# A change to a kernel

A Trainium2 kernel in raw Bass. Each change is traced through the code before it is run; then its result is given, and at the end why.

## The inputs

From the reference program:

~~~python
D_MODEL = 1024
BATCH = 1
SEQ = 128
DEPTH = 2
DEC_BATCH = 1
DEC_SEQ = 512
PAST_LEN = 128
GRID_W = 64
N_MIXERS = 2
RET_HEADS = 4
RET_DK = 256
RET_DV = 512
RET_CHUNK = 128
MLA_HEADS = 8
MLA_Q_RANK = 512
MLA_KV_RANK = 256
MLA_NOPE = 128
MLA_ROPE = 64
MLA_V = 128
ROPE_BASE = 10000.0
ATTN_BLOCK = 128
N_EXPERTS = 16
N_GROUPS = 4
EXPERTS_PER_GROUP = N_EXPERTS // N_GROUPS
TOP_K = 2
GROUP_SCORE_K = 2
EXPERT_FF = 256
EPS = 1e-6
kernel_name = "hybrid_retention_mla_moe_diffusion_step"
F32 = jnp.float32
~~~

The reference program's inputs, by name, type and shape:

~~~text
x_prompt: float32 [1, 128, 1024]
x_sample: float32 [1, 512, 1024]
state_ret_fwd: float32 [1, 1, 4, 256, 512]
state_ret_bwd: float32 [1, 1, 4, 256, 512]
cache_mla_ckv: float32 [1, 1, 128, 256]
cache_mla_kpe: float32 [1, 1, 128, 64]
c: float32 [1, 1024]
c_ctx: float32 [1024]
w_ada: float32 [2, 1024, 6144]
b_ada: float32 [2, 6144]
norm1: float32 [2, 1024]
norm2: float32 [2, 1024]
norm_final: float32 [1024]
ret_w_in: float32 [1, 1024, 8192]
ret_decay: float32 [1, 2, 4]
ret_gn: float32 [1, 2, 2048]
ret_w_out: float32 [1, 2048, 1024]
mla_w_in: float32 [1, 1024, 832]
mla_q_norm: float32 [1, 512]
mla_kv_norm: float32 [1, 256]
mla_w_uq: float32 [1, 512, 1536]
mla_w_uk: float32 [1, 256, 8, 128]
mla_w_uv: float32 [1, 256, 8, 128]
mla_w_o: float32 [1, 1024, 1024]
w_router: float32 [1024, 16]
router_bias: float32 [16]
moe_w_gate: float32 [2, 16, 1024, 256]
moe_w_up: float32 [2, 16, 1024, 256]
moe_w_down: float32 [2, 16, 256, 1024]
~~~

## The kernel

This version passes the check below. Parts that the changes do not touch are left out, as marked.

~~~python
from contextlib import ExitStack
import numpy as np
import concourse.bass as bass
from concourse import mybir
F32 = mybir.dt.float32
I32 = mybir.dt.int32
ALU = mybir.AluOpType
ACT = mybir.ActivationFunctionType
AX = mybir.AxisListType
P = 128
D = 1024
KT = D // P
TS = 512
T = 640
NT = T // P
PT = NT - 1
EPS = 1e-6
RH, DK, DV = 4, 256, 512
MH, NOPE, ROPE, QR, KVR, VD = 8, 128, 64, 512, 256, 128
NE, NG, FF = 16, 4, 256
BIG = 1e30
CAP = T
# ... lines 23 to 33 left out
PRE_ORDER = [(kind, c) for c in range(PRE_CHUNKS) for kind in ("part", "sum")]
PRE_SLOTS = (2, 3, 4, 1)
PRE = len(PRE_ORDER)
PROD = {name: i + 1 for i, name in enumerate(("P1", "PR", "P2", "P6", "P5", "P7", "P4", "P3"))}
# ... lines 38 to 50 stand in the diff
T_BANK = {0: (4, 6, 0, 2, 4), 2: (0, 0, 0, 0, 0)}
R_BANK = (2, 6)
ST_BANK = (3, 7)
# ... lines 54 to 59 left out
def gate_prod(h, name):
    return h * 32 + (17 + GPROD.index(name))
def gate_add(h, name):
    return h * 32 + (23 + GADDS.index(name))
# ... lines 64 to 76 left out
        self.start, self.per, self.first = self.base + self.n * self.step, per, first
# ... lines 78 to 81 left out
class Step:
    def __init__(self, reg, per, u):
# ... lines 84 to 87 left out
        self.half = reg * (per // 2) + u // 2
# ... lines 89 to 99 left out
def build(nc, a, out):
    ctx = ExitStack()
    with ctx:
        def sb(name, shape, dt=F32):
            return ctx.enter_context(nc.sbuf_tensor(name, shape, dt))
        sems = {}
        def S(name):
            if name not in sems:
                sems[name] = ctx.enter_context(nc.semaphore(name))
            return sems[name]
        x = sb("x", [P, NT, D])
        wr = sb("wr", [P, 5 * 4096 + KT * T])
        arena = sb("arena", [P, ARENA])
        ident = sb("ident", [P, P])
        ones = sb("ones", [P, P])
        before = sb("before", [P, P])
# ... lines 116 to 118 left out
        vt2 = sb("vt2", [P, 20])
        mod = sb("mod", [P, 2, 48, 2])
        mod_rows = sb("mod_rows", [96, P])
# ... lines 122 to 129 stand in the diff
        idx16 = sb("idx16", [P, NE])
        idx16p = sb("idx16p", [P, NE])
        ebase = sb("ebase", [P, NE])
# ... lines 133 to 135 left out
        half = sb("half", [P, 1])
# ... lines 137 to 165 left out
        bank = [PSUM[:, i, :] for i in range(8)]
# ... lines 167 to 182 left out
        R = carve([("mask", 1024), ("qdec", 1024), ("q", 1280), ("k", 1280), ("v", 2560), ("sg", 1024),
# ... lines 184 to 203 left out
        T2 = R["sg"]
        p1, u2, u3 = R["qd"], R["kd"], R["t1"]
        X = {"A11": hT[:, 0:4, 0:256], "A12": hT[:, 4:8, 0:256], "A21": hT[:, 0:4, 256:512], "A22": hT[:, 4:8, 256:512],
             "S1": XS[:, 0], "S2": XS[:, 1], "S3": XS[:, 2], "S4": XS[:, 3]}
        X_OF = {"P1": "A11", "P2": "A12", "P3": "S4", "P4": "A22", "P5": "S1", "P6": "S2", "P7": "S3"}
        W_OF = {"P1": "B11", "P2": "B21", "P3": "B22", "P4": "T4", "P5": "T1", "P6": "T2", "P7": "T3"}
        def w_blocks(f, slot):
            if f == 0:
                w = ring(slot).rearrange("p (k c j n) -> p k c j n", k=KT, c=2, j=2)
                b11, b12, b21, b22 = w[:, 0:4, :, 0, :], w[:, 0:4, :, 1, :], w[:, 4:8, :, 0, :], w[:, 4:8, :, 1, :]
                t2 = T2.rearrange("p (k c n) -> p k c n", k=4, c=2)
            else:
                w = ring8(slot)
                b11, b12, b21, b22 = w[:, 0:4, 0:256], w[:, 0:4, 256:512], w[:, 4:8, 0:256], w[:, 4:8, 256:512]
                t2 = T2.rearrange("p (k n) -> p k n", k=4)
            return {"B11": b11, "B12": b12, "B21": b21, "B22": b22, "T1": b11, "T2": t2, "T3": b12, "T4": b21}
# ... lines 220 to 225 left out
        GBUF = {"C22_0": yy[:, 2, :], "C22_1": yy[:, 3, :], "C11_0": yy[:, 0, :], "C11_1": yy[:, 1, :],
                "C21_0": late[:, 0, :], "C12_0": late[:, 1, :], "C21_1": sg[:, 0, :], "C12_1": sg[:, 1, :],
                "PR_0": yy[:, 4, :], "PR_1": sg[:, 1, :]}
        GBUF |= {"p1_0": GBUF["C22_0"], "p1_1": GBUF["C22_1"], "u2_0": GBUF["C12_0"], "u2_1": GBUF["C12_1"],
                 "u3_0": GBUF["C21_0"], "u3_1": GBUF["C21_1"]}
# ... lines 231 to 236 left out
        M = carve([("rows", 6144), ("rt", 1200), ("h2", 2048), ("xg", 2048), ("xgT", 2048),
                   ("act", 512), ("actT", 512), ("ysb", 2048), ("gate2", 1024), ("last", 1024)])
        rows = M["rows"].rearrange("p (g c d) -> p g c d", g=3, c=2)
        rt = [M["rt"][:, 80 * i:80 * i + 80].rearrange("p (t e) -> p t e", t=NT) for i in range(12)]
        last_tok = M["h2"][:, 0:T]
        s_T = M["rt"][:, 0:T]
# ... lines 243 to 248 stand in the diff
        xg = M["xg"].rearrange("p (b d) -> p b d", b=2)
        xgT = M["xgT"].rearrange("p (b k n) -> p b k n", b=2, k=KT)
        h2T = xgT
        gact = M["act"].rearrange("p (b f) -> p b f", b=2)
        gactT = M["actT"].rearrange("p (b j n) -> p b j n", b=2, j=2)
        ysb = M["ysb"].rearrange("p (b d) -> p b d", b=2)
        gate2 = M["gate2"]
        fin_row = M["last"]
        fin = M["xgT"].rearrange("p (b d) -> p b d", b=2)
# ... lines 258 to 281 left out
        junk = {0: R["v"][:, 0:D], 1: wr[:, 12288:12288 + D], 2: A["cqT"][:, 0:D], 3: wr[:, 16896:16896 + D], 4: M["h2"][:, D:2 * D]}
# ... lines 283 to 318 left out
        def tile_cols(t):
            return slice(t * P, (t + 1) * P)
# ... lines 321 to 327 left out
        def overflow(eng, l):
# ... lines 329 to 334 left out
            with eng.If(r > BLK):
                if who == "pool":
# ... lines 337 to 341 left out
                    eng.dma_start(gate_d[l][0:T, :].rearrange("(t p) e -> p t e", p=P), gate_dense).then_inc(S(f"ov_set{l}"), 16)
                    eng.dma_start(h2d[l][T:T + P, :], xg[:, 0, :]).then_inc(S(f"ov_set{l}"), 16)
                    eng.dma_start(gate_d[l][T:T + P, :], gate_dense[:, 0, :]).then_inc(S(f"ov_set{l}"), 16)
# ... lines 345 to 353 left out
                with eng.Fori(0, NE) as e:
                    with eng.Fori(0, nb) as b:
# ... lines 356 to 400 left out
                        if who == "dve":
                            eng.wait_ge(S(f"ov_pe{l}"), n * 4 + 1)
                            nc.vector.tensor_copy(xgT[:, 0].rearrange("p k n -> p (k n)"), banks(0, 2)).then_inc(S(f"ov_ev{l}"), 1)
# ... lines 404 to 424 left out
        def _(sp):
# ... lines 426 to 446 left out
            def head_loads(h):
                first = isinstance(h, int)
                if not first:
                    sp.wait_ge(S("ada_done"), slices_done(h) - 1)
                    sp.wait_ge(S("st_mm"), gate_prod(h, "P6_1") - 32)
                for off in (0, RH * DK):
# ... lines 453 to 459 left out
                for s, off in ((1, 2 * RH * DK), (2, 2 * RH * DK + RH * DV), (3, 2 * RH * DK + 2 * RH * DV)):
# ... lines 461 to 464 left out
                    if s == 2 and not first:
                        sp.wait_ge(S("st_mm"), gate_prod(h, "P4_0") - 32)
                    if s == 3 and not first:
                        sp.wait_ge(S("st_mm"), gate_prod(h, "P3_0") - 32)
                    at = off + h * DV
                    load(s, ring8(s), w_ret[:, :, at:at + DV] if first else w_ret[:, :, bass.ds(at, DV)])
                if first:
                    sp.wait_ge(S("st_mm"), prod_no(h, 0, "P3"))
                    load_slice(0, 1, 0, SLOTS_FIRST[0])
                    sp.wait_ge(S("st_mm"), prod_no(h, 1, "P3"))
# ... lines 475 to 478 left out
                else:
                    at = 2 * RH * DK + h * DV
                    sp.wait_ge(S("st_mm"), prod_no(h, 0, "P3"))
                    load(0, ring8(0), w_ret[:, :, bass.ds(at, DV)])
                    sp.wait_ge(S("op_done"), h * 10)
                    load_slice(1, h - 1, 0, SLOTS_LOOP[0])
                    sp.wait_ge(S("st_mm"), gate_prod(h, "P6_1"))
                    load_slice(1, h - 1, 1, SLOTS_LOOP[1])
                    sp.wait_ge(S("ada_done"), slices_done(h) + 1)
                    load_slice(1, h - 1, 2, SLOTS_LOOP[2])
                    sp.wait_ge(S("ada_done"), slices_done(h) + 3)
                    load_slice(1, h - 1, 3, SLOTS_LOOP[3])
            head_loads(0)
# ... lines 492 to 497 left out
            with sp.Fori(1, RH) as h:
                head_loads(h)
            sp.wait_ge(S("st_mm"), 32 * RH)
            load(4, ring(4).rearrange("p (j n) -> p j n", j=4), w_out[:, 12:16, :])
            def moe_loads(l):
# ... lines 503 to 507 left out
                if l == 0:
                    sp.wait_ge(S("st_mm"), 32 * RH)
                    sp.wait_ge(S("ln_done"), 10 * RH)
                    sp.wait_ge(S("S_saved"), 32 * RH)
# ... lines 512 to 530 left out
                if l == 0:
                    sp.wait_ge(S("op_done"), 10 * RH)
# ... lines 533 to 558 left out
            sp.wait_ge(S("op_done"), 10 * RH + NT)
# ... lines 560 to 595 left out
        def _(pool):
            g = nc.gpsimd
            g.memset(ident[:], 0.0).then_inc(S("gset"), 1)
            g.memset(ones[:], 1.0).then_inc(S("gset"), 1)
            g.memset(before[:], 1.0).then_inc(S("gset"), 1)
            g.memset(half[:], -0.5).then_inc(S("gset"), 1)
# ... lines 602 to 625 left out
            g.iota(no_token[:], pattern=[[1, P]], base=T, channel_multiplier=0).then_inc(S("gset"), 1)
# ... lines 627 to 635 left out
            def rstd(n):
                for t in range(NT):
# ... lines 638 to 641 left out
                    g.tensor_tensor(rs[:, t:t + 1], rs[:, t:t + 1], half[:], ALU.pow).then_inc(S("rstd"), 1)
            rstd(0)
            def head(h, per):
                def qdec_mul(u):
                    t, r = STEPS[u + 2]
                    pool.wait_ge(S("set_a"), 18)
                    if u == 0:
                        pool.wait_ge(S("st_a"), copy_no(h, 1, "C11"))
                        pool.wait_ge(S("st_d"), add_no(h, 1, "C12"))
# ... lines 651 to 709 left out
            for t in range(NT):
# ... lines 711 to 715 left out
                g.tensor_tensor(rv[:, 0:1], rv[:, 0:1], half[:], ALU.pow).then_inc(S("lat_rstd"), 1)
                g.tensor_tensor(rv[:, 1:2], rv[:, 1:2], half[:], ALU.pow).then_inc(S("lat_rstd"), 1)
# ... lines 718 to 720 left out
        def _(pe):
            mmul, tpose = nc.tensor.matmul, nc.tensor.transpose
# ... lines 723 to 726 left out
            tpose(bank[7][:, P:P + 20], vraw2[:], ident[0:20, 0:20]).then_inc(S("rows_T"), 1)
# ... lines 728 to 747 left out
            def panel_T(b, panels_before):
                pe.wait_ge(S("ada_act"), panels_before * 2 + 1)
                for m in range(4):
                    mm = tpose(bank[b][:, tile_cols(m)], stage[:, tile_cols(m)], ident[:])
                mm.then_inc(S("ada_T"), 1)
            def chunk_sum(part, j):
                pre_bank_free(j)
                pe.wait_ge(S("proj_evac"), part + 1)
                for m in range(4):
                    mm = mmul(bank[j % 4][:, 2 * m:2 * m + 2], stage[:, tile_cols(m)], pick2, start=True, stop=True)
                mm.then_inc(S("proj_done"), 1)
            def norm_T(n, src, tiles=range(NT)):
                reuse = 4 if n == 0 else 1
                for t in tiles:
# ... lines 762 to 765 left out
                    for k in range(KT):
                        mm = tpose(banks(T_BANK[n][t], 2)[:, tile_cols(k)], src[:, t % 2, tile_cols(k)], ident[:])
                    mm.then_inc(S("tr"), 1)
            def h2_T(l, t):
# ... lines 770 to 774 left out
                for k in range(KT):
                    mm = tpose(banks(0, 2)[:, tile_cols(k)], h2b[:, t % 4, tile_cols(k)], ident[:])
                mm.then_inc(S("tr"), 1)
            def router(l, t):
# ... lines 779 to 783 left out
                elif l == 0:
                    pe.wait_ge(S("ada_act"), 10)
                for i in range(2):
                    for g in range(4):
                        k = 2 * g + i
                        mm = mmul(bank[ST_BANK[l]][32 * g:32 * g + 32, 0:P], w_rt[:, NE * k:NE * k + 32], h2T[:, t % 2, k, :],
# ... lines 790 to 797 stand in the diff
            for j, (kind, c) in enumerate(PRE_ORDER):
                if kind == "part":
                    chunk(j, PRE_SLOTS[c])
# ... lines 801 to 807 left out
            def out_proj(h, slot):
                def y_T(t):
# ... lines 810 to 817 left out
                    for j in range(4):
                        mm = tpose(bank[4 + t % 2][:, tile_cols(j)], yy[:, t, tile_cols(j)], ident[:])
                    mm.then_inc(S("yt_done"), 1)
                y_T(0)
                for t in range(NT):
# ... lines 823 to 828 left out
                    for hf in range(2):
                        if t:
                            pe.wait_ge(S("op_evac"), h * 10 - 10 + 2 * t + hf - 1)
                        for j in range(4):
                            mm = mmul(bank[6 + hf][:], yT[:, t % 2, j, :],
# ... lines 834 to 836 left out
                    if isinstance(h, int):
                        if t == 1:
                            pe.wait_ge(S("st_d"), 32 * RH + 4)
# ... lines 840 to 844 left out
            def products(h, f, slot):
                first = isinstance(h, int)
                B = w_blocks(f, slot)
                def product(name, start):
# ... lines 849 to 856 left out
                    mm.then_inc(S("st_mm"), 1)
                if f:
                    pe.wait_ge(S("st_a"), copy_no(h, 0, "C11"))
                elif not first:
                    pe.wait_ge(S("st_d"), h * 32 + 4)
                product("P1", True)
                if f:
                    pe.wait_ge(S("st_d"), add_no(h, 0, "C21"))
# ... lines 865 to 872 left out
                mm.then_inc(S("st_mm"), 1)
                pe.wait_ge(S("st_a"), copy_no(h, f, "p1"))
                product("P2", False)
                if f == 0 and not first:
                    pe.wait_ge(S("ada_act"), h * 2 + 2)
                pe.wait_ge(S("st_d"), add_no(h, f, "T2"))
                product("P6", True)
                product("P5", True)
                pe.wait_ge(S("st_d"), add_no(h, f, "u2"))
# ... lines 882 to 884 left out
                pe.wait_ge(S("st_d"), add_no(h, f, "C22"))
                product("P3", False)
            def gate_product(h, name):
                W = gate_w(isinstance(h, int))
                p, tile = name.split("_")
# ... lines 890 to 892 left out
                elif name == "P1_1":
                    pe.wait_ge(S("st_d"), add_no(h, 1, "C12"))
# ... lines 895 to 898 left out
                elif name == "P6_0":
                    pe.wait_ge(S("st_a"), gate_copy(h, "PR_1"))
                    pe.wait_ge(S("st_d"), gate_add(h, "T2"))
                elif p == "P7":
                    pe.wait_ge(S("st_d"), gate_add(h, "u2_" + tile))
                elif name == "P6_1":
                    pe.wait_ge(S("st_d"), gate_add(h, "u3_0"))
                elif p == "P5":
                    pe.wait_ge(S("st_a"), gate_copy(h, "C11_" + tile))
                elif name == "P4_1":
                    pe.wait_ge(S("st_a"), gate_copy(h, "PR_0"))
                    pe.wait_ge(S("st_d"), gate_add(h, "T4"))
                elif p == "P3":
                    pe.wait_ge(S("st_d"), gate_add(h, "C22_" + tile))
                elif name == "P4_0":
                    pe.wait_ge(S("st_d"), gate_add(h, "C21_1"))
# ... lines 915 to 923 left out
                mm.then_inc(S("st_mm"), 1)
            def head(h):
# ... lines 926 to 936 left out
                pe.wait_ge(S("st_d"), add_no(h, 0, "C12"))
# ... lines 938 to 959 left out
                gate_product(h, "PR_0")
                gate_product(h, "PR_1")
                if first:
                    slice_of(7, 2, 0)
                else:
                    pe.wait_ge(S("op_evac"), h * 10)
                for i, (t, r) in enumerate(STEPS):
# ... lines 967 to 969 left out
                    mm = mmul(bank[5][:], attm[:, r, t, :], vv[:, t, :], start=True, stop=not latent)
                    if latent:
# ... lines 972 to 976 left out
                        for j in range(2):
                            mm = mmul(bank[5][:], qd[:, u % 2, j, :], St[:, r, j, :], start=False, stop=(j == 1))
                    mm.then_inc(S("o_done"), 1)
                    if u >= 0:
                        if u == 0 and first:
                            pe.wait_ge(S("ada_act"), 2)
# ... lines 983 to 985 left out
                        for j in range(2):
                            mm = mmul(bank[6 + j][:], kd[:, u % 2, tile_cols(j)], vv[:, STATES[u][0], :], start=True, stop=True)
# ... lines 988 to 990 left out
                    for name in AFTER_STEP.get(i, ()):
# ... lines 992 to 994 left out
                    if first and i == 1:
                        panel_T(7, 0)
                    if i in slices:
# ... lines 998 to 1004 stand in the diff
                tpose(bank[4][0:96, 0:P], mod[:, l].rearrange("p m c -> p (m c)"), ident[:]).then_inc(S("rows_T"), 1)
            head(0)
            pe.wait_ge(S("kd_ready"), NSS)
            rows_T(0)
            per = (4, 4, 1, 1, 0)
            with pe.Fori(1, RH) as h:
                for f, n in zip(full, per):
                    f.enter(h, 1, n)
                head(h)
            for f in full:
                f.leave(RH)
# ... lines 1016 to 1026 stand in the diff
                mmul(bank[5][:, 0:NT * NE], before[:], flat, start=True, stop=False)
                for j in range(NT - 1):
# ... lines 1029 to 1039 stand in the diff
                    pe.wait_ge(S("xd"), l * NE + e.n)
                    for k in range(KT):
                        mm = tpose(banks(0, 2)[:, tile_cols(k)], xg[:, e.par, tile_cols(k)], ident[:])
                    mm.then_inc(S("tr_done"), 1)
                def gate_up(e):
# ... lines 1045 to 1048 left out
                    for k in range(KT):
                        mm = mmul(bank[2][:], xgT[:, e.par, k, :], expert_w(e.buf)[0][:, k].rearrange("p g f -> p (g f)"),
                                  start=(k == 0), stop=(k == KT - 1))
                    mm.then_inc(S("gu_done"), 1)
                def act_T(e):
                    pe.wait_ge(S("act"), l * NE + e.n + 1)
                    pe.wait_ge(S("actT"), l * NE + e.n)
                    for j in range(2):
                        mm = tpose(bank[3][:, tile_cols(j)], gact[:, e.par, tile_cols(j)], ident[:])
                    mm.then_inc(S("at_done"), 1)
                def down(e):
                    pe.wait_ge(S("actT"), l * NE + e.n + 1)
                    if not (isinstance(e.n, int) and e.n < 2):
                        pe.wait_ge(S("yd"), l * NE + e.n - 1)
                    for hf in range(2):
                        for j in range(2):
# ... lines 1065 to 1070 stand in the diff
                overflow(pe, l)
                pe.wait_ge(S("yd"), l * NE + NE)
                pe.wait_ge(S("pick2_set"), l + 4)
                for t in range(NT):
                    if t >= 3:
                        pe.wait_ge(S("x_add"), 10 * RH + l * NT + t - 2)
                    b0 = (4, 6, 2, 4, 6)[t]
                    for hf in range(2):
                        mm = mmul(bank[b0 + hf][:], last_tok[:, tile_cols(t)], ysb[:, 1, hf * 512:hf * 512 + 512],
# ... lines 1080 to 1097 left out
            def lat_T(t):
# ... lines 1099 to 1106 left out
                if t < NT:
                    for j in range(4):
                        tpose(bank[b0][:, tile_cols(j)], cqn[:, t % 2, tile_cols(j)], ident[:])
# ... lines 1110 to 1112 left out
                tpose(bank[b0 + 1][:, tile_cols(2)], kp, ident[:]).then_inc(S("lat_tr"), 1)
            def latent(t):
                pe.wait_ge(S("hTa"), 2 * NT + t + 1)
                pe.wait_ge(S("hTd"), 2 * NT + t + 1)
                if t == 0:
                    pe.wait_ge(S("mw_in"), 32)
                    pe.wait_ge(S("x_add"), 10 * RH + NT)
# ... lines 1120 to 1149 left out
            def head_proj(h):
# ... lines 1151 to 1168 left out
                else:
                    run(bank[7][:, 0:128], qn, lambda k: cqT[:, k, TS:T], 4).then_inc(S("hp_done"), 1)
# ... lines 1171 to 1255 left out
        def _(act):
# ... lines 1257 to 1275 left out
            A_(vt1[:], bank[7][:, 0:P], ACT.Copy).then_inc(S("set_a"), 1)
            A_(vt2[:], bank[7][:, P:P + 20], ACT.Copy).then_inc(S("set_a"), 1)
            def square(n, t):
                if n == 0:
                    act.wait_ge(S(f"x_back{t}"), 16)
                elif n == 1:
                    act.wait_ge(S("x_add"), 10 * RH - 10 + 2 * t + 2)
                elif n == 3:
                    act.wait_ge(S("mx_add"), 2 * t + 2)
                else:
                    act.wait_ge(S("x_add"), 10 * RH + (n // 2 - 1) * NT + t + 1)
# ... lines 1287 to 1289 left out
            def chunk_stage(n):
                act.wait_ge(S("proj_done"), n + 1)
                A_(stage[:], bank[n % 4], ACT.Copy).then_inc(S("proj_evac"), 1)
# ... lines 1293 to 1301 left out
            def panel_stage(b, slices):
                act.wait_ge(S("ada_done"), slices)
                A_(stage[:], bank[b], ACT.Copy).then_inc(S("ada_act"), 1)
            def panel_evac(b, l, panel, panels_before):
# ... lines 1306 to 1308 left out
                A_(dst.rearrange("p (g m) c -> p g m c", g=4), src, ACT.Copy).then_inc(S("ada_act"), 1)
# ... lines 1310 to 1319 left out
            def h2_evac(l, t):
# ... lines 1321 to 1323 left out
                A_(h2T[:, t % 2, 0:4, :].rearrange("p k n -> p (k n)"), bank[0], ACT.Copy).then_inc(S("hTa"), 1)
            def router_copy(l, t):
                act.wait_ge(S("router_mm"), l * NT + t + 1)
                A_(s_T[:, tile_cols(t)], bank[ST_BANK[l]][:, 0:P], ACT.Copy).then_inc(S("rt_copied"), 1)
# ... lines 1328 to 1332 left out
            def y_evac(h, t):
# ... lines 1334 to 1336 left out
                A_(yT[:, t % 2].rearrange("p j n -> p (j n)"), bank[4 + t % 2], ACT.Copy).then_inc(S("yt_evac"), 1)
            def product_copies(h, f):
                act.wait_ge(S("st_mm"), prod_no(h, f, "P1"))
                if f:
                    act.wait_ge(S("st_d"), add_no(h, 0, "u3"))
                A_(p1, bank[BANK_OF["P1"]], ACT.Copy).then_inc(S("st_a"), 1)
                act.wait_ge(S("st_mm"), prod_no(h, f, "PR"))
                if f == 0:
                    dst, src = qk4[:, :, :, TS:T], bank[3].rearrange("p (c j n) -> p c j n", c=2, j=2)
                else:
                    dst, src = vv[:, PT, :], bank[3]
                A_(dst, src, ACT.Copy).then_inc(S("st_a"), 1)
                act.wait_ge(S("st_mm"), prod_no(h, f, "P2"))
                A_(result(f, 0, 0), pair(bank[BANK_OF["P2"]]), ACT.Copy).then_inc(S("st_a"), 1)
            def gate_silu(h, name):
                p, tile = name.split("_")
                if p in ("PR", "C11"):
                    src = name if p == "PR" else "P2_" + tile
                    act.wait_ge(S("st_mm"), gate_prod(h, src))
                    A_(GBUF[name], bank[GBANK[src]], ACT.Silu).then_inc(S("st_a"), 1)
                else:
                    act.wait_ge(S("st_d"), gate_add(h, name))
# ... lines 1359 to 1364 stand in the diff
                else:
                    act.wait_ge(S("S_saved"), h * 32)
                    act.wait_ge(S("ln_done"), h * 10)
                for r in range(2):
# ... lines 1369 to 1375 stand in the diff
                product_copies(h, 1)
                for name in ("P1_0", "P1_1"):
                    act.wait_ge(S("st_mm"), gate_prod(h, name))
                    A_(GBUF["p" + name[1:]], bank[GBANK[name]], ACT.Copy).then_inc(S("st_a"), 1)
# ... lines 1380 to 1394 left out
            def rows_evac(l):
# ... lines 1396 to 1398 left out
                A_(mod_rows[:], bank[4][0:96, 0:P], ACT.Copy).then_inc(S("set_a"), 1)
            head(0)
            rows_evac(0)
            with act.Fori(1, RH) as h:
                head(h)
            act.wait_ge(S("S_saved"), 32 * RH)
            y_evac(RH, 0)
            y_evac(RH, 1)
            for t in range(NT):
# ... lines 1408 to 1411 left out
                    router_copy(0, t - 2)
                if t + 2 < NT:
                    y_evac(RH, t + 2)
# ... lines 1415 to 1424 stand in the diff
                        act.wait_ge(S("gu_done"), l * NE + e.n - 1)
                    A_(xgT[:, e.par, 0:4, :].rearrange("p k n -> p (k n)"), bank[0], ACT.Copy).then_inc(S("xa"), 1)
                def silu(e):
                    act.wait_ge(S("gu_done"), l * NE + e.n + 1)
                    A_(gact[:, e.par, :], bank[2][:, 0:FF], ACT.Silu).then_inc(S("silu"), 1)
                def actT_evac(e):
                    act.wait_ge(S("at_done"), l * NE + e.n + 1)
                    A_(gactT[:, e.par].rearrange("p j n -> p (j n)"), bank[3][:, 0:FF], ACT.Copy).then_inc(S("actT"), 1)
# ... lines 1433 to 1447 left out
            def normalise(t):
# ... lines 1449 to 1451 left out
                A_(xn[1][:, t % 2, :], x[:, t, :], ACT.Copy, scale=rs[:, t:t + 1]).then_inc(S("used"), 1)
            def lat_evac(t):
                act.wait_ge(S("lat_tr"), t + 1)
                for j in range(4):
                    ins = A_(cqT[:, j, tile_cols(t)], bank[2][:, tile_cols(j)], ACT.Copy, scale=vt2[:, 16 + j:17 + j])
# ... lines 1457 to 1480 left out
            for kt in range(6):
                act.wait_ge(S("v_done"), 2 * kt + 1)
                A_(V[:, kt, 0:512], bank[4 + (2 * kt) % 4], ACT.Copy).then_inc(S("va"), 1)
            SCALE = (NOPE + ROPE) ** -0.5
            def head_evac(h):
                act.wait_ge(S("hp_done"), h.n * 4 + 1)
                A_(qnT[:, h.par, 0:TS], bank[1], ACT.Copy).then_inc(S("hp_a"), 1)
                act.wait_ge(S("hp_done"), h.n * 4 + 3)
                A_(knT[:, h.par, 0:512], bank[3], ACT.Copy).then_inc(S("hp_a"), 1)
# ... lines 1490 to 1497 left out
            def probT_evac(h, t):
# ... lines 1499 to 1503 left out
                A_(prT[:, gp].rearrange("p k n -> p (k n)")[:, 0:w], banks(4, 2)[:, 0:w], ACT.Copy).then_inc(S("pt_a"), 1)
# ... lines 1505 to 1521 left out
            def oT_evac(t):
# ... lines 1523 to 1525 left out
                A_(oTb[:, t % 2, 0:4, :].rearrange("p k n -> p (k n)"), bank[2], ACT.Copy).then_inc(S("oTa"), 1)
# ... lines 1527 to 1540 left out
        def _(dve):
# ... lines 1542 to 1551 left out
            def mod_rest(l, lo):
                if lo < 48:
                    m = mod[:, l, lo:48, :]
                    ch.link(v.tensor_tensor(m, m, cols2(vt1[:, 48 * l + lo:48 * l + 48], 48 - lo), ALU.add))
                m = mod[:, l, 32:40, :]
                v.scalar_tensor_tensor(out=m, in0=m, scalar=1.0, in1=cols2(vt2[:, 8 * l:8 * l + 8], 8),
                                       op0=ALU.add, op1=ALU.mult).then_inc(S("modB"), 1)
            def h_evac(n, l, t):
# ... lines 1560 to 1563 left out
                for k in range(4):
                    ins = v.tensor_scalar(hT[:, 4 + k, tile_cols(t)], src[:, tile_cols(k)], a1[:, l, 4 + k, c:c + 1],
# ... lines 1566 to 1587 left out
                if t >= 2:
                    dve.wait_ge(S("router_mm"), l * NT + t - 1)
                v.tensor_copy(h2T[:, t % 2, 4:8, :].rearrange("p k n -> p (k n)"), bank[1]).then_inc(S("hTd"), 1)
# ... lines 1591 to 1597 stand in the diff
            mod_first(0, 16)
            normalise(0)
            normalise(1)
# ... lines 1601 to 1604 left out
            def op_evac(h):
                for t in range(NT):
                    c = 1 if t == PT else 0
                    for hf in range(2):
# ... lines 1609 to 1612 left out
                        v.tensor_tensor(t1, bank[6 + hf], g1[0][:, c, hf * 512:hf * 512 + 512], ALU.mult).then_inc(S("op_evac"), 1)
                        dve.wait_ge(S("op_evac"), n + 1)
# ... lines 1615 to 1620 left out
            def x_sums():
                for name, (p_, q_, op) in (("S1", ("A21", "A22", ALU.add)), ("S2", ("S1", "A11", ALU.subtract)),
# ... lines 1623 to 1626 left out
                    elif name == "S2":
                        dve.wait_ge(S("st_d"), 1)
                    elif name == "S4":
                        dve.wait_ge(S("st_d"), 2)
                    v.tensor_tensor(X[name], X[p_], X[q_], op).then_inc(S("st_d"), 1)
            def product_sums(h, f, slot):
                B = w_blocks(f, slot)
                def done(name):
                    dve.wait_ge(S("st_d"), add_no(h, f, name))
                def made(name):
                    dve.wait_ge(S("st_mm"), prod_no(h, f, name))
                both = lambda name: pair(bank[BANK_OF[name]])
                made("PR")
                v.tensor_tensor(B["T1"], B["B12"], B["B11"], ALU.subtract).then_inc(S("st_d"), 1)
                done("T1")
                v.tensor_tensor(B["T2"], B["B22"], B["T1"], ALU.subtract).then_inc(S("st_d"), 1)
                v.tensor_tensor(B["T3"], B["B22"], B["B12"], ALU.subtract).then_inc(S("st_d"), 1)
                made("P2")
                done("T2")
                v.tensor_tensor(B["T4"], B["T2"], B["B21"], ALU.subtract).then_inc(S("st_d"), 1)
                dve.wait_ge(S("st_a"), copy_no(h, f, "p1"))
                made("P6")
                v.tensor_tensor(u2, bank[BANK_OF["P6"]], p1, ALU.add).then_inc(S("st_d"), 1)
                made("P7")
                v.tensor_tensor(u3, bank[BANK_OF["P7"]], p1, ALU.add).then_inc(S("st_d"), 1)
                done("u3")
                v.tensor_tensor(result(f, 1, 1), both("P5"), pair(u3), ALU.add).then_inc(S("st_d"), 1)
                made("P4")
                v.scalar_tensor_tensor(out=result(f, 1, 0), in0=both("P4"), scalar=-1.0, in1=pair(u3), op0=ALU.mult, op1=ALU.add)\
                    .then_inc(S("st_d"), 1)
                made("P3")
                v.tensor_tensor(result(f, 0, 1), both("P3"), pair(u2), ALU.add).then_inc(S("st_d"), 1)
                done("C12")
            def head(h):
# ... lines 1661 to 1664 left out
                if not first:
                    op_evac(h)
# ... lines 1667 to 1680 left out
                        dve.wait_ge(S("S_done"), h * NSS + u - 1)
                    v.tensor_scalar(kd[:, u % 2, :], bank[4][:, 0:DK], col(kdec, STATES[u][1]), None,
                                    ALU.mult).then_inc(S("kd_ready"), 1)
# ... lines 1684 to 1695 stand in the diff
                        dve.wait_ge(S("st_mm"), gate_prod(h, "P2_1"))
                        ins = v.tensor_tensor(g_b21, t2, g_b21, ALU.subtract)
                    ins.then_inc(S("st_d"), 1)
                def gate_sum(name):
                    c, tile = name.split("_")
                    made = {"u2": "P6", "u3": "P7", "C22": "P5", "C21": "P4", "C12": "P3"}[c] + "_" + tile
                    dve.wait_ge(S("st_mm"), gate_prod(h, made))
# ... lines 1703 to 1706 left out
                    elif c == "C22":
                        dve.wait_ge(S("st_d"), gate_add(h, "u3_" + tile))
                        ins = v.tensor_tensor(dst, src, GBUF["u3_" + tile], ALU.add)
                    elif c == "C21":
                        dve.wait_ge(S("st_d"), gate_add(h, "C22_" + tile))
                        ins = v.scalar_tensor_tensor(out=dst, in0=src, scalar=-1.0, in1=dst, op0=ALU.mult, op1=ALU.add)
                    else:
# ... lines 1714 to 1720 stand in the diff
                weight_sum("T2")
                dve.wait_ge(S("S_in"), h * 32 + 32)
                dve.wait_ge(S("gn_in"), h * 16 + 16)
                seen = set()
                for i, (t, r) in enumerate(STEPS):
# ... lines 1726 to 1749 left out
                        seen.add(t)
                        v.tensor_tensor(yy[:, t, :], t1, gate, ALU.mult).then_inc(S("ln_done"), 1)
                    else:
# ... lines 1753 to 1773 stand in the diff
                head(h)
            ch.c.leave(RH)
            dve.wait_ge(S("ada_act"), 10)
            mod_first(1, 48)
            mod_rest(1, 48)
            op_evac(RH)
            def moe(l):
# ... lines 1781 to 1797 left out
                L(v.tensor_reduce(gsc, pairs, AX.X, ALU.max))
                L(v.tensor_reduce(gmx, t4(gsc), AX.X, ALU.max))
# ... lines 1800 to 1803 left out
                L(v.tensor_reduce(gidx, t4(gkey), AX.X, ALU.min))
# ... lines 1805 to 1807 left out
                def top(src, oh):
                    mx, ix = rq[6][:, 0:NT], rq[7][:, 0:NT]
                    L(v.tensor_reduce(mx, src, AX.X, ALU.max))
# ... lines 1811 to 1832 left out
                v.tensor_tensor(onehot, row_no[:].unsqueeze(1).to_broadcast([P, 2 * NT, P]),
                                rank.unsqueeze(2).to_broadcast([P, 2 * NT, P]), ALU.is_equal).then_inc(S("onehot"), 1)
# ... lines 1835 to 1837 left out
                dve.wait_ge(S("ids_mm"), l + 1)
# ... lines 1839 to 1859 left out
                def x_evac(e):
# ... lines 1861 to 1863 left out
                    v.tensor_copy(xgT[:, e.par, 4:8, :].rearrange("p k n -> p (k n)"), bank[1]).then_inc(S("xd"), 1)
# ... lines 1865 to 1875 left out
                def y_evac(e):
                    dve.wait_ge(S("down_done"), l * NE + e.n + 1)
                    dve.wait_ge(S("gate2_set"), l * NE + e.n + 1)
                    if not (isinstance(e.n, int) and e.n < 2):
                        dve.wait_ge(S(f"y_out{e.par}"), l * (112 if e.par else 128) + e.half * 16)
# ... lines 1881 to 1904 left out
                for t in range(NT):
                    dve.wait_ge(S(f"x_back{t}"), 32 + 16 * l)
                    dve.wait_ge(S("op_done"), 10 * RH + l * NT + t + 1)
# ... lines 1908 to 2085 left out
~~~

## The check

Each version is built for the chip and then run in the instruction-level simulator with its race detector on. The run must end, and the outputs must be finite and agree with the reference within bounds. A version can fail by a data race, a semaphore race, a deadlock, NaN or inf, wrong values, a read of memory that it has not written, or a refusal by the build. The simulator fills memory that was never written with NaN and refuses most reads of bytes that still belong to an earlier tile.

## Change 1, to the kernel above

~~~diff
--- before.py
+++ after.py
@@ -38,13 +38,13 @@
 BANK_OF = {"P1": 1, "P2": 1, "P6": 2, "P7": 2, "P5": 0, "P3": 0, "P4": 3, "PR": 3}
 ADDS = {name: i + 1 for i, name in enumerate(("T1", "T2", "T3", "T4", "u2", "u3", "C22", "C21", "C12"))}
 COPIES = {"p1": 1, "PR": 2, "C11": 3}
-GPROD = ("P1_0", "P1_1", "PR_0", "PR_1", "P2_0", "P2_1", "P6_0", "P7_0", "P5_0", "P6_1", "P7_1", "P5_1",
+GPROD = ("P1_0", "P1_1", "PR_0", "PR_1", "P2_0", "P2_1", "P6_0", "P5_0", "P7_0", "P6_1", "P5_1", "P7_1",
          "P4_1", "P3_1", "P4_0", "P3_0")
-GADDS = ("T1", "T2", "T3", "u2_0", "T4", "u3_0", "C22_0", "u2_1", "u3_1", "C22_1", "C21_1", "C12_1", "C21_0", "C12_0")
+GADDS = ("T1", "T2", "T3", "u2_0", "u3_0", "C22_0", "u2_1", "T4", "u3_1", "C22_1", "C21_1", "C12_1", "C21_0", "C12_0")
 GCOPIES = ("p1_0", "p1_1", "PR_0", "PR_1", "C11_0", "C11_1", "C22_0", "C22_1", "C21_1", "C12_1", "C21_0", "C12_0")
 GBANK = {"P1_0": 1, "P2_0": 1, "P5_0": 1, "P3_0": 1, "P1_1": 0, "P2_1": 0, "P5_1": 0, "P3_1": 0, "PR_0": 3, "PR_1": 2,
          "P6_0": 2, "P7_0": 2, "P6_1": 2, "P7_1": 2, "P4_1": 3, "P4_0": 3}
-AFTER_STEP = {0: ("P2_0", "P2_1"), 1: ("P6_0", "P7_0"), 2: ("P5_0", "P6_1"), 3: ("P7_1", "P5_1"), 4: ("P4_1",),
+AFTER_STEP = {0: ("P2_0", "P2_1", "P6_0"), 1: ("P5_0", "P7_0"), 2: ("P6_1", "P5_1"), 3: ("P7_1",), 4: ("P4_1",),
               5: ("P3_1",), 6: ("P4_0",), 7: ("P3_0",)}
 GATE_OF = {(4, 0): "PR_0", (4, 1): "PR_1", (0, 0): "C11_0", (2, 1): "C22_0", (1, 0): "C11_1", (3, 1): "C22_1",
            (3, 0): "C21_1", (1, 1): "C12_1", (2, 0): "C21_0", (0, 1): "C12_0"}
@@ -122,8 +122,9 @@
         a1 = sb("a1", [P, 2, 8, 2])
         cond = sb("cond", [P, KT * 2 + 30])
         stage = sb("stage", [P, 512])
-        pick16 = sb("pick16", [P, NE])
-        pick2 = pick16[:, 0:2]
+        pick32 = sb("pick32", [P, 2 * NE])
+        pick16, pick2 = pick32[:, 0:NE], pick32[:, 0:2]
+        spare = sb("spare", [P, 1])
         w_rt = sb("w_rt", [P, KT * NE + NE])
         bias_row = sb("bias_row", [P, NE])
         kv_row = sb("kv_row", [P, KVR])
@@ -243,6 +244,7 @@
         rq = [M["rt"][:, 960 + 20 * i:980 + 20 * i] for i in range(12)]
         h2b = arena[:, 6144 + 1200:6144 + 1200 + 4 * D].rearrange("p (b d) -> p b d", b=4)
         onehot = M["xgT"][:, 0:10 * P].rearrange("p (q n) -> p q n", n=P)
+        sums_T = M["xgT"][:, 10 * P:11 * P]
         pairs = M["rt"][:, 640:760].rearrange("p (q e) -> p q e", e=6)
         sent = M["rt"][:, 640:960].rearrange("p (q o e) -> p q o e", o=2, e=NE)
         gate_dense = M["rt"][:, 480:560].rearrange("p (t e) -> p t e", t=NT)
@@ -790,8 +792,8 @@
                                   start=(i == 0), stop=(i == 1), tile_position=(0, 32 * g))
                 mm.then_inc(S("router_mm"), 1)
             def router_sum(l, t):
-                pe.wait_ge(S("rt_copied"), l * NT + t + 1)
-                mmul(bank[R_BANK[l]][:, t * NE:(t + 1) * NE], s_T[:, tile_cols(t)], pick16[:], start=True, stop=True)\
+                pe.wait_ge(S("rt_copied"), l * (NT + 1) + t + 1)
+                mmul(bank[R_BANK[l]][:, t * NE:(t + 1) * NE], s_T[:, tile_cols(t)], pick16, start=True, stop=True)\
                     .then_inc(S("rt_sum"), 1)
             pe.wait_ge(S("set_a"), 19)
             pe.wait_ge(S("pick2_set"), 3)
@@ -998,7 +1000,7 @@
                         if slices[i] % 4 == 0:
                             pe.wait_ge(S("st_d"), gate_add(h, "u3_1"))
                         slice_of(2, slices[i] % 4, slots_of[slices[i]])
-                    if i == 9:
+                    if i == (8 if first else 9):
                         panel_T(2, 1 if first else h + 1)
             def rows_T(l):
                 pe.wait_ge(S("modB"), l + 1)
@@ -1016,11 +1018,19 @@
             out_proj(RH, 4)
             pe.wait_ge(S("yt_evac"), NT * RH)
             rows_T(1)
+            def idle_products(b, n):
+                for _ in range(n):
+                    mmul(bank[b][:, 0:P], ident[:], ident[:], start=True, stop=True)
+            IDLE_BANK = (7, 2)
             def moe(l):
                 router(l, NT - 2)
+                if l == 0:
+                    pe.wait_ge(S("op_evac"), 10 * RH)
+                idle_products(IDLE_BANK[l], 8)
                 h2_T(l, NT - 1)
                 router(l, NT - 1)
                 router_sum(l, NT - 1)
+                idle_products(IDLE_BANK[l], 20)
                 pe.wait_ge(S("sel"), l + 1)
                 msk = rt[3]
                 flat = msk.rearrange("p t e -> p (t e)")
@@ -1029,11 +1039,15 @@
                     mmul(bank[5][:, (j + 1) * NE:NT * NE], ones[:],
                          msk[:, j:j + 1, :].to_broadcast([P, NT - 1 - j, NE]), start=False, stop=(j == NT - 2))
                 mmul(bank[5][:, NT * NE:2 * NT * NE], ones[:], flat, start=True, stop=True).then_inc(S("rank_done"), 1)
+                idle_products(IDLE_BANK[l], 8)
                 pe.wait_ge(S("onehot"), l + 1)
                 for q in range(2 * NT):
-                    mm = mmul(bank[6][:, 0:32], onehot[:, q, :], sent[:, q].rearrange("p o e -> p (o e)"),
-                              start=(q == 0), stop=(q == 2 * NT - 1))
-                mm.then_inc(S("ids_mm"), 1)
+                    g = q % 4
+                    mm = mmul(bank[6][32 * g:32 * g + 32, P:2 * P], sent[:, q].rearrange("p o e -> p (o e)"), onehot[:, q, :],
+                              start=(q < 4), stop=(q + 4 >= 2 * NT), tile_position=(0, 32 * g))
+                mm.then_inc(S("rt_sum"), 1)
+                pe.wait_ge(S("rt_copied"), (l + 1) * (NT + 1))
+                mmul(bank[6][:, 0:32], sums_T, pick32[:], start=True, stop=True).then_inc(S("ids_mm"), 1)
                 def gathered_T(e):
                     pe.wait_ge(S(f"gath{e.par}"), l * 128 + e.half * 16 + 16)
                     pe.wait_ge(S("xa"), l * NE + e.n)
@@ -1065,6 +1079,7 @@
                             mm = mmul(bank[4 + 2 * e.par + hf][:], gactT[:, e.par, j, :],
                                       expert_w(e.buf)[1][:, j, hf * 512:hf * 512 + 512], start=(j == 0), stop=(j == 1))
                     mm.then_inc(S("down_done"), 1)
+                idle_products(IDLE_BANK[l], 26)
                 gathered_T(fixed(0, 4))
                 pe_step(pe, gate_up, gathered_T, down, act_T)
                 down(fixed(NE - 1, 4))
@@ -1359,6 +1374,7 @@
                     A_(GBUF[name], GBUF[name], ACT.Silu).then_inc(S("st_a"), 1)
             def head(h):
                 first = isinstance(h, int)
+                product_copies(h, 0)
                 if first:
                     act.wait_ge(S("set_a"), 10)
                     act.wait_ge(S("set_a"), 18)
@@ -1369,7 +1385,6 @@
                     act.dma_start(St[:, r], s_in[r][h]).then_inc(S("S_in"), 16)
                 gsrc = gn_in[:, h * DV:h * DV + DV] if first else gn_in[:, bass.ds(h * DV, DV)]
                 act.dma_start(gn, gsrc.partition_broadcast(P)).then_inc(S("gn_in"), 16)
-                product_copies(h, 0)
                 if not first:
                     for t in range(NT):
                         y_evac(h, t)
@@ -1415,10 +1430,13 @@
             rows_evac(1)
             def moe(l):
                 router_copy(l, NT - 2)
+                A_(spare[:], half[:], ACT.Sigmoid)
                 h2_evac(l, NT - 1)
                 router_copy(l, NT - 1)
-                act.wait_ge(S("rt_sum"), l * NT + NT)
+                act.wait_ge(S("rt_sum"), l * (NT + 1) + NT)
                 A_(rt[0].rearrange("p t e -> p (t e)"), bank[R_BANK[l]][:, 0:NT * NE], ACT.Sigmoid).then_inc(S("sig_s"), 1)
+                act.wait_ge(S("rt_sum"), (l + 1) * (NT + 1))
+                A_(sums_T, bank[6][:, P:2 * P], ACT.Copy).then_inc(S("rt_copied"), 1)
                 def x_evac(e):
                     act.wait_ge(S("tr_done"), l * NE + e.n + 1)
                     if not (isinstance(e.n, int) and e.n < 2):
@@ -1591,7 +1609,7 @@
             dve.wait_ge(S("gset"), 20)
             v.memset(cond[:, 16:46], 0.0).then_inc(S("pick2_set"), 1)
             v.memset(w_rt[:, KT * NE:KT * NE + NE], 0.0).then_inc(S("pick2_set"), 1)
-            v.tensor_reduce(pick16[:], ident[:].rearrange("p (g c) -> p c g", g=4)[:, 0:NE, :], AX.X, ALU.add)\
+            v.tensor_reduce(pick32[:], ident[:].rearrange("p (g c) -> p c g", g=4), AX.X, ALU.add)\
                 .then_inc(S("pick2_set"), 1)
             dve.wait_ge(S("set_a"), 21)
             dve.wait_ge(S("proj_evac"), PRE)
@@ -1684,12 +1702,13 @@
                 t2 = gate_t2(first)
                 def weight_sum(name):
                     if name == "T1":
-                        dve.wait_ge(S("st_mm"), gate_prod(h, "PR_1"))
+                        dve.wait_ge(S("st_mm"), gate_prod(h, "PR_0"))
                         ins = v.tensor_tensor(g_b11, g_b12, g_b11, ALU.subtract)
                     elif name == "T2":
                         dve.wait_ge(S("st_d"), gate_add(h, "T1"))
                         ins = v.tensor_tensor(t2, g_b22, g_b11, ALU.subtract)
                     elif name == "T3":
+                        dve.wait_ge(S("st_mm"), gate_prod(h, "PR_1"))
                         ins = v.tensor_tensor(g_b12, g_b22, g_b12, ALU.subtract)
                     else:
                         dve.wait_ge(S("st_d"), gate_add(h, "T2"))
@@ -1714,7 +1733,7 @@
                         dve.wait_ge(S("st_d"), gate_add(h, "u2_" + tile))
                         ins = v.tensor_tensor(dst, src, dst, ALU.add)
                     ins.then_inc(S("st_d"), 1)
-                sums = {1: ("u2_0", "T4", "u3_0"), 2: ("C22_0", "u2_1"), 3: ("u3_1", "C22_1"), 4: ("C21_1",), 5: ("C12_1",),
+                sums = {0: ("T3", "u2_0"), 1: ("u3_0", "C22_0"), 2: ("u2_1", "T4"), 3: ("u3_1", "C22_1"), 4: ("C21_1",), 5: ("C12_1",),
                         6: ("C21_0",), 7: ("C12_0",)}
                 k_decay(0)
                 weight_sum("T1")
@@ -1753,21 +1772,20 @@
                         ch.link(v.tensor_tensor(t1, t1, gate, ALU.mult))
                         v.tensor_tensor(yy[:, t, :], yy[:, t, :], t1, ALU.add).then_inc(S("ln_done"), 1)
                     dve.wait_ge(S("ln_done"), h * 10 + i + 1)
-                    if i == 0:
-                        weight_sum("T3")
                     for name in sums.get(i, ()):
-                        if name == "T4":
+                        if name[0] == "T":
                             weight_sum(name)
                         else:
                             gate_sum(name)
+                    if first and i == 8:
+                        dve.wait_ge(S("ada_act"), 4)
+                        mod_rest(0, 16)
             x_sums()
             dve.wait_ge(S("gset"), 23)
             dve.wait_ge(S("set_a"), 2)
             ch.link(v.tensor_scalar(R["mask"], R["mask"], DK ** -0.5, None, ALU.mult))
             ch.link(v.tensor_scalar(kdec[:], kdec[:], DK ** -0.5, None, ALU.mult))
             head(0)
-            dve.wait_ge(S("ada_act"), 4)
-            mod_rest(0, 16)
             dve.wait_ge(S("g1_in0"), 32)
             with dve.Fori(1, RH) as h:
                 ch.c.enter(h, 1, 25)
~~~

### Trace

1. Hunks in order.
- `GPROD`, `GADDS` and `AFTER_STEP` are reordered (`st_mm`, `st_d` numbering).
- `pick32` [P,32] replaces `pick16`, and `spare` is added.
- `sums_T` is placed in `M["xgT"]`, columns 1280 to 1407.
- `router_sum` waits on `l*(NT+1)+t+1`.
- `panel_T(2,…)` moves to i=8 in the first head.
- PE gains `idle_products` in bank 7 (l=0) and bank 2 (l=1), and a wait on `op_evac`.
- The id matmuls become four column tiles plus a `pick32` product in bank 6.
- ACT moves `product_copies(h, 0)` first, adds a dummy Sigmoid, and copies `sums_T`.
- DVE fills `pick32`, has T1 wait for PR_0 and T3 for PR_1, changes `sums`, and moves `mod_rest(0, 16)` to i=8.

2. Do the numbers match the issue order? PE issues P2_0, P2_1, P6_0 | P5_0, P7_0 | P6_1, P5_1 | P7_1 | P4_1 | P3_1 | P4_0 | P3_0, after P1_0, P1_1, PR_0, PR_1. That is `GPROD` 0 to 15, values 17 to 32. DVE issues T1, T2 | T3, u2_0 | u3_0, C22_0 | u2_1, T4 | u3_1, C22_1 | C21_1 | C12_1 | C21_0 | C12_0. That is `GADDS` 0 to 13, values 23 to 36, so a head still adds 32 after the four x sums.

3. Banks under the new order.
- P6_0 (bank 2) waits for the PR_1 copy and T2.
- P5_0 (bank 1) waits for the C11_0 copy of P2_0. Its weight T1 is already covered by P6_0's wait.
- P7_0 (bank 2) waits for u2_0, which evacuates P6_0 and comes after T3.
- P6_1 (bank 2) waits for u3_0, and P7_1 for u2_1.
- P5_1 (bank 0) waits for C11_1, and P3_1 for C22_1.
- P4_1 waits for the PR_0 copy and T4.

No bank is overwritten before its reader.

4. Can PE and DVE block each other? DVE at i=0 needs P6_0, which PE issues after step 0 and which needs only T2, done before the loop. PE at step 1 needs u2_0 from DVE step 0. DVE at step 1 needs P7_0 and P5_0, both in PE step 1. DVE step 2 needs P6_1 in PE step 2, whose u3_0 comes from DVE step 1. DVE step 3 needs P7_1 in PE step 3, which waits for u2_1 of step 2. The chain always advances.

5. Buffers: u3_0 reads p1_0 in `yy[:, 2]` before C22_0 overwrites it, as both are DVE work in that order and C22_0 waits for u3_0. u2_1 lands in `sg[:, 1]`, where PR_1's gate sits, but at i=2 as before. u2_0 writes `late[:, 1]` at i=0 instead of i=1. What `late` aliases is in the omitted lines, so this stays open.

6. T1 now waits only for PR_0. It overwrites b11, read by P1 and by PR_0; `GATE_OF` makes PR_0 column block 0, so the overwrite is covered. T3 overwrites b12 after PR_1, and T1 and T2 have read b12/b22. But T1 reads b12 in slot 3: is slot 3 loaded? PR_0 and PR_1 are issued back to back with no wait printed between them. PE's wait for slot 3 is either in the omitted lines before them or in an omitted `gate_product` branch. In the second case T1 would read an unordered DMA, unless another wait covers the load of slot 3. The deciding line is left out, so this is the largest residual risk.

7. SP waits by name: slot 2 after P4_0 (T4, and T1 used by P5_1 earlier), slot 3 after P3_0 (T3 used by P7_1 earlier), T2's place after P6_1, which is still T2's last reader. These hold.

8. `product_copies(h, 0)` first: `p1` is `qd`, last read by the previous head's PE matmuls. The copy waits for P1 of head h, and the Trainium skill's tensor page says matmuls complete in program order. The q/k destinations were read by PE too. The St and gn loads still follow `S_saved` and `ln_done`. PE's projections do not need St, so delaying those DMAs forms no cycle in the printed lines.

9. First-head panel: stage makes `ada_act` 3, PE transposes after step 8, evacuation makes 4, and DVE waits for 4 at i=8 before its step 9. PE's slice of step 8, if any, comes before `panel_T`. A slice at 9 would deadlock, as would an ACT wait on DVE step 9 before the evacuation; both lists are omitted. `mod_rest` adds one chain link, as before, only for head 0, so the loop's `enter(h, 1, 25)` is unaffected.

10. Router counts: per layer five `router_copy` plus one `sums_T` gives 6 `rt_copied`, and five sums plus one id group gives 6 `rt_sum`. For l=1, t=0 PE waits 7; the Sigmoid waits 11; the ACT copy waits 12; PE waits 12. An old-form wait hidden in `router` would be one short in layer 1. However, `router_sum(l, NT-2)` appears nowhere in `moe` between the routers, which suggests `router` itself calls it for t-1, and that carries the new count.

11. Id matmuls: q=0..9, g=q%4. Starts are q=0..3, one per quadrant. Stops are q=6,7,8,9, the last of g=2,3,0,1. The PSUM page makes zero regions bank × quadrant, so the starts do not disturb each other. Output [32,128] each fills 128 partitions of bank 6, columns 128 to 255. `pick32[p,c]` is 1 for p%32=c, from `ident` reshaped with g=4, c=32, so the last product gives sum over g, [128 rows, 32], equal to the old result. Bank 6's ACT read is ordered by `rt_copied` before the second product starts.

12. `sums_T` overlaps `h2T[:, 1]`, read by the router of t=3, before `rt_sum` on PE. It does not touch `onehot` (0 to 1279). `x_evac` of expert 1 rewrites it after `tr_done`, past the ids product. 1408 columns fit in 2048.

13. Idle products, l=0: bank 7 was last read by DVE `op_evac`; PE waits 40, which `op_evac(RH)` reaches before DVE's `moe`. l=1: bank 2 was last seen in `oT_evac`, whose result PE needed for its projection. Later `gate_up` uses bank 2 on PE itself. Bank 7 meets expert 1's `down` only later, on PE. The router sum bank is 2 for l=0 and 6 for l=1, so neither clashes.

14. `spare` is written by ACT only and never read. `half` is set by the early Pool memset, which precedes anything ACT does here through the `rstd` chain. Small operands, legal sizes.

15. Weighing: no printed line produces a fault. The open points are T1's read of slot 3, `late` at i=0 and the slice steps. The riskiest visible new access is the bank 7 idle product, closed by `pe.wait_ge(S("op_evac"), 10 * RH)`. The forecast is a pass, with a data race over slot 3 the main alternative.

Verdict before the run: it passes the check (chance of passing: 70 in 100).

### Result

The version failed with a data race.

~~~text
RaceCondition: Single-core race (core 0)
READ(wr) without proper synchronization with prior op WRITE(wr) that updates ring_full0 to 160, but this READ only waited on ring_full0 >= 144. The prior op is SDMA packets on HWDGE queue of SP (qSPDynamicHW) engines 0,1,2,3,4,5,6,7,8,9,10,11,12,13,14,15 (#41 on engine 0).
Prior Instruction I-174 :  SP DMACopy out=[dt.float32@wr_set:[[25600, 128], [2048, 2], [1, 2048]], R64[SP_bcreg0_lo:SP_bcreg0_hi]] in=[dt.float32@in_w_ada_set:R[SP_tmp_172][[6144, 128], [786432, 2], [1, 2048]], R64[SP_bcreg0_lo:SP_bcreg0_hi]] queue=qSPDynamicHW mode=Copy oob_is_err=True cce_op=AluOpType.bypass single_packet=False ant_dge_precooked=True  update:S[ring_full0]+=16
Current Instruction I-6914 : DVE TensorTensor wait:S[st_mm]>=R[DVE_tmp_6750] out=[dt.float32@wr_set+10240:[[25600, 128], [1, 2048]]] in=[dt.float32@wr_set:[[25600, 128], [1, 2048]], dt.float32@wr_set+10240:[[25600, 128], [1, 2048]]] op=AluOpType.subtract  update:S[st_d]++1
~~~

## Trying a fix

The message pairs two accesses to `wr` in a loop head. The prior SP DMACopy fills 4096 columns from `wr` 0, raising `ring_full0` to 160. The current DVE subtract reads columns 0 to 2047 and updates 10240 to 12287 in place, having waited for only 144. It is T4, `g_b21 = t2 - g_b21`; that `gate_t2` puts `t2` in slot 0 is likely, its lines being left out. SP refills slot 0 after `gate_prod(h, "P6_1")`. P6_1 waits for u3_0. T4 used to precede u3_0, but the new `GADDS` and `sums` put it after u2_1, which itself waits for P6_1. Step 7 overlooked this DVE reader. The slice load must also wait for T4. An SP wait supplies that and keeps the new order. Slots 2 and 3 are released by later products.

~~~diff
--- before.py
+++ after.py
@@ -486,4 +486,5 @@
                     load_slice(1, h - 1, 0, SLOTS_LOOP[0])
                     sp.wait_ge(S("st_mm"), gate_prod(h, "P6_1"))
+                    sp.wait_ge(S("st_d"), gate_add(h, "T4"))
                     load_slice(1, h - 1, 1, SLOTS_LOOP[1])
                     sp.wait_ge(S("ada_done"), slices_done(h) + 1)
~~~

T4 raises `st_d` to `h * 32 + 30`, so the load now follows both readers of T2. DVE reaches T4 in step 2 and needs only products through P6_1. Slice 0 waits for u3_1 of step 3, so slice 1 is consumed later still and no cycle is visible. The layer 1 waits in the left-out lines of `router` and the idle products come after the stopping point and could hide a second fault. A pass is more likely. Chance of passing: 74 in 100.

The patched version passed the check.

The run confirms that ordering the slice load after T4 removes the reported race; the patched version was not run on a chip. It cures the fault. It gives up the overlap of that load with T4. On DVE, u2_1 waits for P6_1 and comes before T4, so the T4 wait covers both readers, and the kept P6_1 wait adds no order. That `t2` lies in slot 0 rested on left-out lines, and was marked as likely; the message bears it out, since the in-place subtract has `wr` columns 0 to 2047 as its other input.

## Why change 1 failed

The rule is that every reader of a buffer, on every engine, must finish before a load may rewrite it. It follows from the code and the message. Before the change, the wait on P6_1 covered T4 only through u3_0. On a chip the load and the read would be unordered too, so T4 could take ada weights for T2 and spoil P4. How often was not run.

The trace in hindsight. Step 7 went wrong: "T2's place after P6_1, which is still T2's last reader. These hold." It counted only PE's products, while the printed T4 branch reads `t2` on DVE.

Step 2 had already written the DVE order "u2_1, T4". Since `made` for u2_1 is P6_1, setting that order beside SP's wait would have shown the race. The lines that define `gate_t2` and `SLOTS_LOOP` are left out, but step 7 itself placed T2 under that guard.

Step 15 then wrote "no printed line produces a fault", which was false for SP's printed wait and the printed new place of T4, and it ranked the wrong risks. Slot 3 for T1, `late` at i=0 and the slice steps are not touched by the repair, and the patched version carries them unchanged and passed. Step 4 tested PE and DVE against each other for a deadlock, which held, but no step tested SP's loads against DVE's new order.

To carry over. When sums are moved past the product that a buffer-reload wait names, list every reader of that buffer on all engines, in-place weight sums included, and check that some wait before the load still orders it after each of them.
